# A change to a kernel

A Trainium2 kernel in raw Bass. Each change is traced through the code before it is run; then its result is given, and at the end why.

## The inputs

From the reference program:

~~~python
D_MODEL = 1024
BATCH = 1
SEQ = 512
DEPTH = 1
DEC_BATCH = 8
DEC_SEQ = 1
PAST_LEN = 2048
PAGE_SIZE = 128
HEAD_DIM = 64
HEADS_A = 8
DILATED_CONFIGS = ((128, 1), (512, 4), (2048, 16))
WINDOW_A = 2048
HEADS_B = 8
KV_HEADS_B = 2
GROUP_B = HEADS_B // KV_HEADS_B
WINDOW_B = 128
BLOCK = 128
ROPE_THETA = 10000.0
NORM_EPS = 1e-6
NEG_INF = -1e30
SCALE = HEAD_DIM ** -0.5
WIDTH_A = HEADS_A * HEAD_DIM
WIDTH_B = HEADS_B * HEAD_DIM
KV_WIDTH_B = KV_HEADS_B * HEAD_DIM
IN_WIDTHS = (WIDTH_A, WIDTH_A, WIDTH_A, WIDTH_B, KV_WIDTH_B, KV_WIDTH_B, D_MODEL, D_MODEL)
D_IN = sum(IN_WIDTHS)
SPLIT_POINTS = tuple(int(v) for v in np.cumsum(IN_WIDTHS)[:-1])
N_KEYS = 128
N_EXPERTS = N_KEYS * N_KEYS
PEER_HEADS = 8
PEER_TOPK = 16
PEER_HALF = 128
PEER_QUERY_DIM = 2 * PEER_HALF
PEER_CHUNK = 128
kernel_name = 'hybrid_dilated_swa_peer_step'
_drawn_inputs = setup_inputs
def setup_inputs(seed: int = 0) -> dict:
    key = jax.random.key(seed)
    ks = jax.random.split(key, 20)
    def nrm(k, shape, scale):
        return jax.random.normal(k, shape, jnp.float32) * scale
    win_a = min(WINDOW_A, PAST_LEN)
    win_b = min(WINDOW_B, PAST_LEN)
    return {
        'x_prompt': nrm(ks[0], (BATCH, SEQ, D_MODEL), 1.0),
        'x_sample': nrm(ks[1], (DEC_BATCH, DEC_SEQ, D_MODEL), 1.0),
        'cache_a_k': nrm(ks[2], (DEPTH, DEC_BATCH, win_a, HEADS_A, HEAD_DIM), 1.0),
        'cache_a_v': nrm(ks[3], (DEPTH, DEC_BATCH, win_a, HEADS_A, HEAD_DIM), 1.0),
        'cache_b_k': nrm(ks[4], (DEPTH, DEC_BATCH, win_b, KV_HEADS_B, HEAD_DIM), 1.0),
        'cache_b_v': nrm(ks[5], (DEPTH, DEC_BATCH, win_b, KV_HEADS_B, HEAD_DIM), 1.0),
        'norm_mix': 1.0 + nrm(ks[6], (DEPTH, D_MODEL), 0.1),
        'w_in': nrm(ks[7], (DEPTH, D_MODEL, D_IN), D_MODEL ** -0.5),
        'w_branch_a': nrm(ks[8], (DEPTH, WIDTH_A, D_MODEL), WIDTH_A ** -0.5),
        'w_branch_b': nrm(ks[9], (DEPTH, WIDTH_B, D_MODEL), WIDTH_B ** -0.5),
        'w_out': nrm(ks[10], (DEPTH, D_MODEL, D_MODEL), D_MODEL ** -0.5),
        'sink_b': nrm(ks[11], (DEPTH, HEADS_B), 0.5),
        'norm_ffn': 1.0 + nrm(ks[12], (DEPTH, D_MODEL), 0.1),
        'w_peer_q': nrm(ks[13], (DEPTH, D_MODEL, PEER_HEADS * PEER_QUERY_DIM), D_MODEL ** -0.5),
        'peer_sub_keys': nrm(ks[14], (DEPTH, 2, N_KEYS, PEER_HALF), PEER_HALF ** -0.5),
        'peer_u': nrm(ks[15], (DEPTH, N_EXPERTS, D_MODEL), D_MODEL ** -0.5),
        'peer_v': nrm(ks[16], (DEPTH, N_EXPERTS, D_MODEL), 0.5),
        'norm_final': 1.0 + nrm(ks[17], (D_MODEL,), 0.1),
    }
def setup_inputs(seed=0):
    import zlib
    import numpy as np
    out = dict(_drawn_inputs(seed))
    spreads = {}
    factors = {'sink_b': 7.301}
    for name, (base, spread) in spreads.items():
        noise = np.random.default_rng([zlib.crc32(name.encode()), seed]).standard_normal(out[name].shape)
        drawn = base * np.exp(spread * noise) if base else spread * noise
        out[name] = __import__('jax').numpy.asarray(drawn.astype(out[name].dtype))
    for name, factor in factors.items():
        out[name] = (out[name] * factor).astype(out[name].dtype)
    return out
~~~

## The kernel

This version passes the check below. Parts that the changes do not touch are left out, as marked.

~~~python
import numpy as np
import concourse.bass as bass
from concourse import mybir
from contextlib import ExitStack
P = 128
D = 1024
KO = D // P
SEQ, DEC, PAST = 512, 8, 2048
TILES = SEQ // P
SAMPLE = TILES
ALL = TILES + 1
HD, HA, HB, KVB = 64, 8, 8, 2
NH = HA + HB
WA, WB, WK = HA * HD, HB * HD, KVB * HD
QA, KA, VA, QB, KB, VB = 0, WA, 2 * WA, 3 * WA, 3 * WA + WB, 3 * WA + WB + WK
ZW = 3 * WA + WB + 2 * WK
# ... lines 17 to 20 left out
CHUNK = 512
NK, PH, TOPK = 128, 8, 16
# ... lines 23 to 26 left out
RECTS_AT = [(a, na, nb, sum(m * n for _, m, n in RECTS[:i])) for i, (a, na, nb) in enumerate(RECTS)]
CAND = sum(m * n for _, m, n in RECTS)
LOW = -3e38
# ... lines 30 to 36 stand in the diff
ROUNDS = (TILES * SLOTS + DEC) // G
UQ = (TILES * SLOTS + DEC) // QUAD
PROMPT_Q = TILES * SLOTS // QUAD
TILE_Q = SLOTS // QUAD
LAGS_FIRST = {"query": 0, "query_out": 0, "score": 1, "score_out": 1, "lists": 2, "sums": 3, "pick": 4, "spread": 5, "weigh": 5,
# ... lines 42 to 45 left out
def layout():
# ... lines 47 to 51 left out
    for i in range(TILES * NH):
        x = i
        t, hd = divmod(i, NH)
# ... lines 55 to 79 left out
            put(x, "sample_pv", 2 * (i - 11))
            put(x, "sample_pv", 2 * (i - 11) + 1)
# ... lines 82 to 89 stand in the diff
        put(d, "out", t, 0)
        put(e, "out", t, 1)
    for t in range(ALL):
# ... lines 93 to 107 left out
        for half in range(2):
# ... lines 109 to 134 left out
for _pieces in PE_PLAN:
    for _piece in _pieces:
# ... lines 137 to 142 stand in the diff
    for s in range(slots):
        b = buffers(s)
        where.append(b)
        before.append(last.get(b))
        filled.append(where.count(b))
        last[b] = s
# ... lines 149 to 152 left out
def hybrid_step_kernel(nc, x_p, x_s, cak, cav, cbk, cbv, g_mix, w_in, w_a, w_b, w_o, sink, g_ffn, w_pq, subk,
# ... lines 154 to 158 left out
    g_scratch = nc.dram_tensor("g_scratch", (DEC, 2 * D), f32).ap()
    hn_scratch = nc.dram_tensor("hn_scratch", (DEC, D), f32).ap()
    with ExitStack() as ctx:
        def sb(name, shape, dt=f32):
            return ctx.enter_context(nc.sbuf_tensor(name, shape, dt))
        KTW, KBTW = (WA // P) * SEQ, KVB * SEQ
        arena = sb("arena", [P, ALL * ZW + KTW + KBTW])
        GT = sb("GT", [P, ALL, 2 * D])
        WR = sb("WR", [P, 16 * D])
        XS = sb("XS", [P, KO * ALL * P])
        PP = sb("PP", [P, 2 * D])
        GF = sb("GF", [P, 2 * D])
        ident = sb("ident", [P, P])
# ... lines 172 to 197 left out
        Z = arena[:, 0:ALL * ZW].rearrange("p (t n) -> p t n", t=ALL)
# ... lines 199 to 201 left out
        w_ring = [WR[:, i * KO * CHUNK:(i + 1) * KO * CHUNK].rearrange("p (k n) -> p k n", k=KO) for i in range(2)]
        qT = arena[:, SAMPLE * ZW:SAMPLE * ZW + D].rearrange("p (k n) -> p k n", k=KO)
        O = arena[:, SAMPLE * ZW + D:SAMPLE * ZW + 2 * D]
        KD = arena[:, SAMPLE * ZW + 2 * D:SAMPLE * ZW + 2 * D + 4 * HD]
        oT = [Z[:, t, 0:D].rearrange("p (k n) -> p k n", k=KO) for t in range(TILES)]
        Pr = PP[:, 0:D].rearrange("p (a n) -> p a n", a=2)
        PrT = PP[:, D:2 * D].rearrange("p (a n) -> p a n", a=2)
# ... lines 209 to 218 left out
        s1 = s0 + 3 * WA + 2 * D
        sS = SA[:, s1:s1 + 5 * 64].rearrange("p (c n) -> p c n", c=5)
# ... lines 221 to 234 stand in the diff
        Ssc = XS[:, D + 512:2 * D].rearrange("p (b c n) -> p b c n", b=2, c=2)
        eF = GF[:, 768:768 + SLOTS]
# ... lines 237 to 249 stand in the diff
        yss, ysum, ystd, yrstd = stats[:, 76:78], stats[:, 78:79], stats[:, 79:80], stats[:, 80:81]
        gsum, grec = stats[:, 82:84], stats[:, 84:86]
        nm_s, den_s, rden_s, es_s = stats[:, 86:88], stats[:, 88:90], stats[:, 92:94], stats[0:64, 94:95]
        epsc = stats[:, 90:91]
        bank = [ctx.enter_context(nc.psum_tensor(f"bank{i}", [P, CHUNK], f32)) for i in range(8)]
        acc = [bank[6:8], bank[2:4]]
        S = {}
        def sem(name):
            S[name] = ctx.enter_context(nc.semaphore(name))
# ... lines 259 to 267 stand in the diff
                  "eV", "vi", "wS", "copies_b"):
# ... lines 269 to 274 stand in the diff
        w_in_v = w_in.rearrange("(k p) n -> p k n", p=P)
        w_a_v = w_a.rearrange("(k p) n -> p k n", p=P)
        w_b_v = w_b.rearrange("(k p) n -> p k n", p=P)
        w_o_v = w_o.rearrange("(k p) n -> p k n", p=P)
        w_pq_v = w_pq.rearrange("(k p) n -> p k n", p=P)
# ... lines 280 to 284 left out
        def filled(eng, *item):
            eng.wait_ge(full[misc_bank(*item)], MISC0 + MISC[item] // 2 + 1)
            return bank[misc_bank(*item)]
        def emptied(eng, *item):
# ... lines 289 to 294 stand in the diff
                sp.dma_start(GT[:, t, 0:D], x_p[t * P:(t + 1) * P, :]).then_inc(S["x_in"], 16)
            sp.wait_ge(S["x_zero"], 1)
            sp.dma_start(GT[0:DEC, SAMPLE, 0:D], x_s).then_inc(S["x_in"], 16)
            sp.dma_start(ident[:, :], ident_d).then_inc(S["id_in"], 16)
            sp.dma_start(gmix[:, :], g_mix.rearrange("(k p) -> p k", p=P), allow_slow_non_contiguous=True).then_inc(S["id_in"], 16)
            sp.dma_start(w_ring[1][:, :, 0:2 * WK], w_in_v[:, :, KB:KB + 2 * WK]).then_inc(S["w_in1"], 16)
            sp.dma_start(w_ring[0], w_in_v[:, :, 0:CHUNK]).then_inc(S["w_in0"], 16)
            sp.dma_start(GF[:, 0:768], masks_d).then_inc(S["const_in"], 16)
            sp.dma_start(GF[:, 768:1408], rope_d).then_inc(S["const_in"], 16)
            sp.dma_start(sbias, sbias_d).then_inc(S["const_in"], 16)
            sp.dma_start(iota[:, :], iota_d.partition_broadcast(P)).then_inc(S["const_in"], 16)
            sp.dma_start(nsink[:, :], sink.partition_broadcast(P)).then_inc(S["const_in"], 16)
            for b in range(DEC):
                sp.dma_start(nsink_bh[b * HB:(b + 1) * HB, :], sink.rearrange("(h o) -> h o", o=1)).then_inc(S["const_in"], 16)
            sp.dma_start(skT[:, :, :], subk.rearrange("c n d -> n c d")).then_inc(S["const_in"], 16)
            def chunk(c):
                sp.dma_start(w_ring[c % 2], w_in_v[:, :, CHUNK_AT[c]:CHUNK_AT[c] + CHUNK]).then_inc(S[f"w_in{c % 2}"], 16)
            def past(k, landed, ca, cb, b):
                sp.dma_start(k[:, 0:WA], ca[b, PAST - P:PAST, :]).then_inc(landed, 16)
                sp.dma_start(k[0:FAR, WA:2 * WA], ca[b, PAST - CHUNK:PAST - P:4, :]).then_inc(landed, 16)
                sp.dma_start(k[0:FAR, 2 * WA:3 * WA], ca[b, 0:PAST - CHUNK:16, :]).then_inc(landed, 16)
# ... lines 316 to 321 left out
            sp.wait_ge(full[2 + SAMPLE], 1)
            chunk(1)
            sp.wait_ge(S["kvzero"], 2)
# ... lines 325 to 336 left out
            sp.dma_start(avs[:, PAST - 1, :], Z[0:DEC, SAMPLE, VA:VA + WA]).then_inc(S["q_out"], 16)
            sp.dma_start(bks[:, P - 1, :], Z[0:DEC, SAMPLE, KB:KB + WK]).then_inc(S["q_out"], 16)
            sp.dma_start(bvs[:, P - 1, :], Z[0:DEC, SAMPLE, VB:VB + WK]).then_inc(S["q_out"], 16)
            sp.wait_ge(S["q_out"], 96)
# ... lines 341 to 343 left out
            sp.wait_ge(full[5], 5)
            chunk(5)
            for t in range(TILES):
                sp.wait_ge(S["rot"], t + 1)
                rows = slice(t * P, (t + 1) * P)
                sp.dma_start(akp[rows, :], Z[:, t, KA:KA + WA]).then_inc(stored[t], 16)
                sp.dma_start(avp[rows, :], Z[:, t, VA:VA + WA]).then_inc(stored[t], 16)
                if t == TILES - 1:
                    sp.dma_start(bkp, Z[:, t, KB:KB + WK]).then_inc(stored[t], 16)
                    sp.dma_start(bvp, Z[:, t, VB:VB + WK]).then_inc(stored[t], 16)
# ... lines 354 to 362 left out
            for b in range(DEC):
                if b >= 3:
                    sp.wait_ge(S["sO"], b - 2)
                past(vals[b % 3], S[f"v_in{b % 3}"], cav, cbv, b)
                present(vals[b % 3], S[f"v_in{b % 3}"], avs, bvs, b)
# ... lines 368 to 429 stand in the diff
            sp.wait_ge(S["y_out"], 16 * ALL)
            for t in range(TILES):
                sp.wait_ge(stored[t], 32 if t < TILES - 1 else 64)
# ... lines 433 to 435 left out
        def _(pool):
            nc.gpsimd.memset(GT[:, SAMPLE, 0:D], 0.0).then_inc(S["x_zero"], 1)
            nc.gpsimd.memset(epsc, EPS).then_inc(S["eps"], 1)
            nc.gpsimd.memset(WM[:, :, :], 0.0).then_inc(S["eps"], 1)
            nc.gpsimd.memset(kv[0], 0.0).then_inc(S["kvzero"], 1)
            nc.gpsimd.memset(kv[1], 0.0).then_inc(S["kvzero"], 1)
            pool.wait_ge(S["w_in0"], 16)
# ... lines 443 to 459 left out
            def fetch_u(s):
# ... lines 461 to 464 left out
                if s == 0:
                    filled(pool, "out", 0, 1, 0)
                if U_OLD[s] is not None:
                    pool.wait_ge(S["u_used"], U_OLD[s] + 1)
                pool.nop(nofuse=True)
# ... lines 470 to 478 stand in the diff
                    pool.wait_ge(S["v_used"], V_OLD[s] // G + 1)
                pool.nop(nofuse=True)
                gather(V[V_AT[s]], pv, expert_v(s), v_landed[V_AT[s]])
# ... lines 482 to 492 left out
        def _(act):
            act.wait_ge(S["x_in"], XLOADS)
# ... lines 495 to 498 left out
            act.wait_ge(S["stat"], ALL)
            nc.scalar.activation(std, ss, ACT.Sqrt, bias=epsc, scale=1.0 / D).then_inc(S["std"], 1)
            for m in range(ALL):
                act.wait_ge(full[2 + m], 1)
                nc.scalar.activation(Z[:, m, KB:KB + 2 * WK], bank[2 + m][:, 0:2 * WK], ACT.Copy).then_inc(free[2 + m], 1)
            for c in range(4):
                for m in Z_ORDER:
                    act.wait_ge(full[2 + m], 2 + c)
                    nc.scalar.activation(Z[:, m, CHUNK_AT[c]:CHUNK_AT[c] + CHUNK], bank[2 + m][:, :], ACT.Copy)\
                        .then_inc(free[2 + m], 1)
            def evac(dst, *item, blocks=4, cols=P):
                b = filled(act, *item)
                nc.scalar.activation(dst, b[:, 0:blocks * P].rearrange("p (k n) -> p k n", n=P)[:, :, 0:cols], ACT.Copy)\
                    .then_inc(free[misc_bank(*item)], 1)
            def exp_scores(t, hd):
                n = (t + 1) * P if hd < HA else min(t + 1, 2) * P
                act.wait_ge(free[hd % 2], nth(t, hd) + 1)
                nc.scalar.activation(Pr[:, hd % 2, 0:n], Pr[:, hd % 2, 0:n], ACT.Exp, bias=nm[:, hd:hd + 1], scale=-1.0,
# ... lines 517 to 526 stand in the diff
                act.wait_ge(S["u_used"], TOPK * (n + 1))
# ... lines 528 to 533 left out
            for pieces in PLAN:
                for stage, *at in pieces:
# ... lines 536 to 547 left out
                    elif stage == "turn_w":
                        n = at[0]
                        act.wait_ge(S["w"], n + 1)
                        if n >= 2:
                            act.wait_ge(S["diag"], 2 * n - 2)
# ... lines 553 to 598 left out
                    elif stage == "square":
# ... lines 600 to 604 left out
                        nc.scalar.activation(junk if t >= 2 else XS[:, 0:D], resid[t], ACT.Square, accum_out=hss).then_inc(S["hstat"], 1)
# ... lines 606 to 624 left out
                    elif stage == "finish" and at[1] == 0:
                        t = at[0]
# ... lines 627 to 633 stand in the diff
                        act.wait_ge(S["ysum"], at[0] + 1)
# ... lines 635 to 637 left out
        def _(pe):
            pe.wait_ge(S["id_in"], 32)
            def transpose_x(m):
                pe.wait_ge(S["xs"], m + 1)
                for half in range(2):
                    if m:
                        pe.wait_ge(free[half], m)
# ... lines 645 to 647 left out
                    last.then_inc(full[half], 1)
            transpose_x(0)
            for m in range(ALL):
                if m + 1 < ALL:
                    transpose_x(m + 1)
                pe.wait_ge(free[0], m + 1)
                pe.wait_ge(free[1], m + 1)
                pe.wait_ge(S["w_in1"], 16)
# ... lines 656 to 658 left out
                last.then_inc(full[2 + m], 1)
            for c in range(4):
                pe.wait_ge(S[f"w_in{c % 2}"], 16 * (c // 2 + 1 + c % 2))
                for m in Z_ORDER:
                    pe.wait_ge(free[2 + m], 1 + c)
# ... lines 664 to 666 left out
                    last.then_inc(full[2 + m], 1)
            def take(*item):
                i = MISC[item]
                pe.wait_ge(free[4 + i % 2], MISC0 + i // 2)
# ... lines 671 to 678 left out
            def score(t, hd):
                lo, hi = span(t, hd)
                h = hd % 8
                r = slice(HD * (h % 2), HD * (h % 2) + HD)
                pe.wait_ge(free[hd % 2], nth(t, hd))
                keys = KT[r, h // 2, lo * P:hi * P] if hd < HA else KBT[r, h // 4, lo * P:hi * P]
                nc.tensor.matmul(bank[hd % 2][:, 0:(hi - lo) * P], qT[r, (hd // 8) * 4 + h // 2, :], keys,
                                 start=True, stop=True).then_inc(full[hd % 2], 1)
# ... lines 687 to 707 stand in the diff
                if b == 0:
                    pe.wait_ge(free[6], 6)
                    emptied(pe, "sample_turn", 0)
# ... lines 711 to 720 left out
                last.then_inc(S["sO"], 1)
            def quad(q):
                v = q - LAG
                if not 0 <= v < UQ:
                    return
                t = v // TILE_Q
# ... lines 727 to 736 stand in the diff
                    emptied(pe, "out", t, 1, 0)
                    for c in range(2):
                        nc.tensor.matmul(b[c][0:n, :], ident[0:n, 0:n], resid[t][0:n, c * CHUNK:(c + 1) * CHUNK],
# ... lines 740 to 751 left out
                pe.wait_ge(S["diag"], v // 2 + 1)
# ... lines 753 to 763 left out
            for pieces in PE_PLAN:
                for stage, *at in pieces:
# ... lines 766 to 799 left out
                    elif stage == "post":
                        t = at[0]
                        pe.wait_ge(S["onorm"], 2 * t + 2)
# ... lines 803 to 816 left out
                    elif stage == "sample_turn":
                        pe.wait_ge(S["sW"], 2)
                        b, landed = take("sample_turn", 0)
                        for c in range(5):
                            last = nc.tensor.transpose(b[:, c * 64:(c + 1) * 64], sP[:, c * P:(c + 1) * P], ident[0:64, 0:64])
                        last.then_inc(landed, 1)
                    elif stage == "sample_pv":
                        sampled(at[0])
# ... lines 825 to 831 stand in the diff
                            emptied(pe, "post", t, 0)
                            emptied(pe, "post", t, 1)
                        outs = oT[t] if t < TILES else oTs
# ... lines 835 to 841 stand in the diff
                        t = at[0]
                        n = P if t < TILES else DEC
                        pe.wait_ge(S["merged"], 2 * MIX_ORDER[t] + 2)
                        for half in range(2):
                            b, landed = take("merged", t, half)
                            for k in range(4):
                                col = (4 * half + k) * P
                                last = nc.tensor.transpose(b[:, k * P:k * P + n], gate_a[t][0:n, col:col + P], ident[0:n, 0:n])
                            last.then_inc(landed, 1)
# ... lines 851 to 862 stand in the diff
                        t = at[0]
                        pe.wait_ge(S["hn"], t + 1)
                        transposes(hidden[t][:, 0:CHUNK], 4, "hidden", t, 0)
                        transposes(hidden[t][:, CHUNK:D], 4, "hidden", t, 1)
                    elif stage == "query":
# ... lines 868 to 882 stand in the diff
                        t, h = at
                        emptied(pe, "query", t, h, 0)
# ... lines 885 to 888 left out
                    elif stage == "sample_turn_lists":
                        pe.wait_ge(S["gated"], ALL * PH)
                        for i, src in enumerate((eF, gate_all[:, SAMPLE % 2, :])):
                            b, landed = take("sample_turn_lists", i)
                            nc.tensor.transpose(b[:, 0:P], src, ident[:, :]).then_inc(landed, 1)
        @block.vector
        def _(dve):
# ... lines 896 to 905 left out
            for t in range(ALL):
                V_.tensor_scalar(GT[:, t, D:2 * D], GT[:, t, 0:D], rstd[:, t:t + 1], None, ALU.mult).then_inc(S["xs"], 1)
            dve.wait_ge(S["id_in"], 32)
            for m in range(ALL):
                for half in range(2):
                    dve.wait_ge(full[half], m + 1)
                    V_.tensor_tensor(xT[:, 4 * half:4 * half + 4, m * P:(m + 1) * P],
                                     bank[half][:, :].rearrange("p (k n) -> p k n", k=4),
                                     gmix[:, 4 * half:4 * half + 4].unsqueeze(2).to_broadcast([P, 4, P]), ALU.mult)\
                        .then_inc(free[half], 1)
            for e in range(G):
                mark(V_.tensor_copy(idG[R * e:R * e + R, :], ident[R * e:R * e + R, R * e:R * e + R]))
            dve.wait_ge(S["const_in"], CONSTS)
            mark(V_.tensor_scalar(nsink[:, :], nsink[:, :], -1.0, None, ALU.mult))
            mark(V_.tensor_scalar(nsink_bh[:, :], nsink_bh[:, :], -1.0, None, ALU.mult))
            def rotate(t):
                dve.wait_ge(free[2 + t], 5)
# ... lines 923 to 934 left out
                dve.sem_inc(S["rot_s" if t == SAMPLE else "rot"], 1)
            for t in Z_ORDER:
                rotate(t)
            dve.wait_ge(S["q_out"], 96)
            def scored(t, hd):
                lo, hi = (0, t + 1) if hd < HA else (max(t - 1, 0), t + 1)
                n = (hi - lo) * P
# ... lines 942 to 948 stand in the diff
            def normalise(t, br):
                hs = slice(8 * br, 8 * br + 8)
                if br:
                    for i in range(2):
                        dve.wait_ge(free[i], nth(t, NH - 2 + i) + 1)
                    mark(V_.tensor_tensor(es, nm[:, 8:16], nsink[:, :], ALU.subtract))
                    settle()
                    dve.sem_inc(S["es_in"], 1)
                    dve.wait_ge(S["es_out"], t + 2)
                    mark(V_.tensor_tensor(den[:, 8:16], den[:, 8:16], es, ALU.add))
                    settle()
                else:
                    dve.wait_ge(S["probs"], NH * t + 8)
                    if t:
                        filled(dve, "post", t - 1, 0)
                        filled(dve, "post", t - 1, 1)
# ... lines 965 to 975 stand in the diff
                dve.wait_ge(S[f"q_in{b % 2}"], 16 * (b // 2 + 1))
# ... lines 977 to 991 left out
            def sample_soft():
# ... lines 993 to 1002 left out
                dve.sem_inc(free[misc_bank("sample_soft", 0)], 1)
                dve.sem_inc(free[misc_bank("sample_soft", 1)], 1)
# ... lines 1005 to 1125 left out
            def weights(n):
                dve.wait_ge(S["gelu"], n + 1)
                dve.wait_ge(S["gated"], n + 1)
                if n == 8:
                    dve.wait_ge(stored[3], 64)
                if n >= 16:
                    dve.wait_ge(S["wS"], n - 15)
                h = n % PH
                V_.tensor_tensor(wq[n % 16], gelus[:, n % 4, :], gate_all[:, n // PH % 2, h * TOPK:(h + 1) * TOPK], ALU.mult)\
                    .then_inc(S["w"], 1)
# ... lines 1136 to 1143 stand in the diff
                                 wS[:, n % 2, 8 * half:8 * half + 8].unsqueeze(2).to_broadcast([P, 8, R]), ALU.mult)\
                    .then_inc(S["diag"], 1)
            for pieces in PLAN:
                for stage, *at in pieces:
# ... lines 1148 to 1155 left out
                    elif stage == "turned":
# ... lines 1157 to 1159 left out
                        for c in range(2):
                            V_.tensor_copy(KD.rearrange("p (g c d) -> p g c d", g=KVB, c=2)[:, :, c, :],
                                           Z[:, t, KB:KB + WK].rearrange("p (g d) -> p g d", g=KVB)).then_inc(S["kd"], 1)
                    elif stage == "first":
                        scored(at[0], 0)
# ... lines 1165 to 1174 stand in the diff
                        sample_qk(at[0])
                    elif stage == "sample_soft":
# ... lines 1177 to 1181 left out
                    elif stage == "branches":
# ... lines 1183 to 1188 left out
                        for br, g in enumerate((ga, gb)):
                            b = filled(dve, "branches", t, c, br)
                            V_.tensor_tensor(g, g, b[0:n, :], ALU.mult).then_inc(free[misc_bank("branches", t, c, br)], 1)
                        emptied(dve, "branches", t, c, 0)
                        emptied(dve, "branches", t, c, 1)
                        V_.tensor_tensor(ga, ga, gb, ALU.add).then_inc(S["merged"], 1)
# ... lines 1195 to 1201 stand in the diff
                    elif stage == "norm":
                        t = at[0]
                        dve.wait_ge(S["hstd"], t + 1)
                        if t == 0:
                            dve.wait_ge(S["gffn_in"], 16)
# ... lines 1207 to 1226 left out
                    elif stage == "finish" and at[1] == 2:
# ... lines 1228 to 1230 left out
                        if t == 0:
                            dve.wait_ge(S["gfin_in"], 16)
# ... lines 1233 to 1292 left out
~~~

## The check

Each version is built for the chip and then run in the instruction-level simulator with its race detector on. The run must end, and the outputs must be finite and agree with the reference within bounds. A version can fail by a data race, a semaphore race, a deadlock, NaN or inf, wrong values, a read of memory that it has not written, or a refusal by the build. The simulator fills memory that was never written with NaN and refuses most reads of bytes that still belong to an earlier tile.

## Change 1, to the kernel above

~~~diff
--- before.py
+++ after.py
@@ -30,7 +30,7 @@
 FAR = 96
 QUAD = 4
 GATES = 4 * ALL
-SLOT0, LAG = 31, 36
+SLOT0, LAG = 31, 11
 G = 2
 R = P // G
 NHEADS = TILES * PH
@@ -82,8 +82,8 @@
         elif i == 15:
             put(x, "sample_own")
     put(SLOT0 + 34, "post", TILES - 1)
-    for t, (a, b, c, d, e) in {0: (19, 20, 21, 21, 22), 1: (33, 34, 35, 35, 36), 2: (50, 51, 52, 52, 53),
-                               SAMPLE: (56, 57, 58, 58, 59), 3: (67, 68, 69, 69, 70)}.items():
+    for t, (a, b, c, d, e) in {0: (19, 20, 21, 21, 22), 1: (33, 34, 35, 35, 36), 2: (66, 67, 68, 73, 74),
+                               SAMPLE: (68, 69, 70, 75, 76), 3: (70, 71, 72, 77, 78)}.items():
         put(a, "branches", t, 0)
         put(b, "branches", t, 1)
         put(c, "merged", t)
@@ -137,6 +137,8 @@
         for _j in range(USES.get(_piece[0], 0)):
             MISC[_piece + (_j,)] = len(MISC)
 MISC0 = 5
+BATCHES = ((0,), (1,), (2, SAMPLE, 3))
+BATCH = {t: i for i, ts in enumerate(BATCHES) for t in ts}
 MIX_ORDER = {t: i for i, t in enumerate((0, 1, 2, SAMPLE, 3))}
 def ring(slots, buffers):
     where, filled, before, last = [], [], [], {}
@@ -221,14 +223,16 @@
         sP = SA[0:64, s1 + 320:s1 + 320 + 640]
         sPT = SA[:, s0:s0 + 320].rearrange("p (c n) -> p c n", c=5)
         vals = kv + [SA[:, s0 + 320:s0 + 320 + KVW]]
-        w_ab = WR[:, 0:8 * D].rearrange("p (k n) -> p k n", k=8)
-        w_out = WR[:, 8 * D:16 * D].rearrange("p (k n) -> p k n", k=KO)
+        w_mix = w_ring
         mT = oT + [KD[:, 0:KO * DEC].rearrange("p (k n) -> p k n", k=KO)]
         gate_a = [GT[:, t, 0:D] for t in range(TILES)] + [Z[:, 1, 0:D]]
-        gate_b = [GT[:, t, D:2 * D] for t in range(TILES)] + [Z[:, 2, 0:D]]
+        gate_b = [GT[:, t, D:2 * D] for t in range(TILES)] + [Z[:, 2, D:2 * D]]
         hidden, resid = gate_a, gate_b
         w_q0 = GT[:, SAMPLE, :].rearrange("p (k n) -> p k n", k=KO)
-        w_q = WR[:, :].rearrange("p (k n) -> p k n", k=KO)
+        wide = [WR[:, j * 2 * D:(j + 1) * 2 * D] for j in range(4)] + [arena[:, ALL * ZW:ALL * ZW + 2 * D], PP[:, :]]
+        w_q = [w_q0] + [a.rearrange("p (k n) -> p k n", k=KO) for a in wide]
+        w_q7 = [a.rearrange("p (k n) -> p k n", k=4) for a in (arena[:, ALL * ZW + 2 * D:ALL * ZW + 3 * D],
+                                                               arena[:, SAMPLE * ZW:SAMPLE * ZW + D])]
         gfin, gffn = Z[:, 3, D:2 * D], GF[:, D:2 * D]
         hnT = XS[:, 0:D].rearrange("p (k n) -> p k n", k=KO)
         qpT = XS[:, D:D + 512].rearrange("p (b c n) -> p b c n", b=2, c=2)
@@ -237,13 +241,12 @@
         topv = GF[:, 896:960].rearrange("p (b c k) -> p b c k", b=2, c=2)
         topi = GF[:, 960:1024].bitcast(u32).rearrange("p (b c k) -> p b c k", b=2, c=2)
         U = [XS[:, (2 + j) * D:(3 + j) * D] for j in range(3)] + [Z[:, 0, 0:D]]
-        V = [arena[:, ALL * ZW + j * D:ALL * ZW + (j + 1) * D] for j in range(3)] + [PP[:, 0:D], PP[:, D:2 * D]]
-        V += [Z[:, t, D:2 * D] for t in range(3)]
-        diag = [Z[:, SAMPLE, j * 512:j * 512 + 8 * R].rearrange("p (s c) -> p s c", s=8) for j in range(2)]
+        V = [WR[:, (8 + j) * D:(9 + j) * D] for j in range(8)]
+        diag = [Z[:, j, QB:QB + 8 * R].rearrange("p (s c) -> p s c", s=8) for j in range(2)]
         wq = [Z[:, 2 + n // 8, 2 * D + n % 8 * TOPK:2 * D + (n % 8 + 1) * TOPK] for n in range(16)]
         eVu = [Z[:, t, 2 * D:2 * D + SLOTS].bitcast(u32) for t in range(2)]
         hbc = [WR[:, j * D:(j + 1) * D] for j in range(DEC)]
-        junk = O
+        junk, yjunk = O, [Z[:, c, VA:VA + CHUNK] for c in range(2)]
         ss, std, rstd = stats[:, 0:5], stats[:, 5:10], stats[:, 10:15]
         nm, den, rden, es = stats[:, 16:32], stats[:, 32:48], stats[:, 48:64], stats[:, 64:72]
         hss, hstd, hrstd = stats[:, 72:73], stats[:, 73:74], stats[:, 74:75]
@@ -259,9 +262,9 @@
             return S[name]
         full = [sem(f"full{i}") for i in range(8)]
         free = [sem(f"free{i}") for i in range(8)]
-        for n in ("x_in", "const_in", "w_in0", "w_in1", "wab_in", "wout_in", "wq_in0", "wq_in1", "wq_in2", "wq_in3", "wq0_in", "gffn_in", "gfin_in",
+        for n in ("x_in", "const_in", "w_in0", "w_in1", "ab_in0", "ab_in1", "out_in0", "out_in1", "wq0_in", "gffn_in", "gfin_in",
                   "x_zero", "copies", "stat", "std", "rstd", "xs", "rot", "rot_s", "probs", "pv", "onorm", "merged",
-                  "x_again", "dve", "kvzero", "q_out", "kv_in0", "kv_in1", "q_in0", "q_in1", "v_in0", "v_in1", "v_in2",
+                  "dve", "kvzero", "q_out", "kv_in0", "kv_in1", "q_in0", "q_in1", "v_in0", "v_in1", "v_in2",
                   "qk", "sP", "sE", "sW", "sO", "sT", "hn", "hstat", "hstd", "u_used", "v_used", "gelu", "w", "diag",
                   "ystat", "ysum", "ystd", "y_out", "gexp_in", "gexp", "chosen", "listed", "gated", "y_ready", "hn_out",
                   "id_in", "es_in", "es_out", "sg", "swm", "tT", "kd", "eps", "g_out", "ga_in", "gb_in",
@@ -269,6 +272,8 @@
             sem(n)
         stored = [sem(f"stored{t}") for t in range(TILES)]
         u_landed = [sem(f"u_landed{j}") for j in range(UR)]
+        wq_in = [sem(f"wq_in{h}") for h in range(PH)]
+        x_again_in = [sem(f"x_again{t}") for t in range(ALL)]
         v_landed = [sem(f"v_landed{j}") for j in range(VR)]
         hb_in = [sem(f"hb_in{b}") for b in range(DEC)]
         block = ctx.enter_context(nc.Block())
@@ -289,6 +294,10 @@
             eng.wait_ge(free[misc_bank(*item)], MISC0 + MISC[item] // 2 + 1)
         def nth(t, hd):
             return 5 + 8 * t + hd // 2
+        def turn_at(t, hd):
+            return (2 + hd % 2, 5 + hd // 2) if t == 0 else (2, 13 + NH * (t - 1) + hd)
+        def values_at(t, br):
+            return (6 + br, 5 * (1 - br)) if t == 0 else (3, 13 + 2 * (t - 1) + br)
         @block.sync
         def _(sp):
             for t in range(TILES):
@@ -368,62 +377,87 @@
                 if b == 2:
                     sp.wait_ge(S["sW"], 2)
                     sp.dma_start(gffn, g_ffn.partition_broadcast(P)).then_inc(S["gffn_in"], 16)
-            filled(sp, "gate", GATES - ALL - 1, 0)
-            sp.dma_start(w_ab[:, 0:4, :], w_a_v).then_inc(S["wab_in"], 16)
-            filled(sp, "gate", GATES - 1, 0)
-            sp.dma_start(w_ab[:, 4:8, :], w_b_v).then_inc(S["wab_in"], 16)
-            sp.wait_ge(S["sO"], DEC)
-            sp.dma_start(w_out, w_o_v).then_inc(S["wout_in"], 16)
+            def branch_weights(batch, c):
+                if batch == 0:
+                    filled(sp, "gate", GATES - 1 - (1 - c) * ALL, 0)
+                else:
+                    filled(sp, "out", BATCHES[batch - 1][-1], c, 0)
+                cols = slice(c * CHUNK, (c + 1) * CHUNK)
+                sp.dma_start(w_mix[c][:, 0:4, :], w_a_v[:, :, cols]).then_inc(S[f"ab_in{c}"], 16)
+                sp.dma_start(w_mix[c][:, 4:8, :], w_b_v[:, :, cols]).then_inc(S[f"ab_in{c}"], 16)
+            def out_weights(batch, c):
+                filled(sp, "branches", BATCHES[batch][-1], c, 1)
+                sp.dma_start(w_mix[c], w_o_v[:, :, c * CHUNK:(c + 1) * CHUNK]).then_inc(S[f"out_in{c}"], 16)
+            def query_weights(n):
+                if n:
+                    filled(sp, "query", (n - 1) // PH, (n - 1) % PH, 0)
+                h = n % PH
+                sp.dma_start(w_q0, w_pq_v[:, :, 2 * h * P:(2 * h + 2) * P]).then_inc(S["wq0_in"], 16)
+            def x_again(t):
+                sp.wait_ge(S["merged"], 2 * MIX_ORDER[t] + 2)
+                n = P if t < TILES else DEC
+                sp.dma_start(gate_b[t][0:n, :], x_p[t * P:(t + 1) * P, :] if t < TILES else x_s).then_inc(x_again_in[t], 16)
+            def kept_weights(h):
+                sp.dma_start(w_q[h], w_pq_v[:, :, 2 * h * P:(2 * h + 2) * P]).then_inc(wq_in[h], 16)
+            branch_weights(0, 0)
+            branch_weights(0, 1)
             emptied(sp, "gate", GATES - ALL, 0)
             sp.dma_start(g_scratch, GT[0:DEC, SAMPLE, :]).then_inc(S["g_out"], 16)
             sp.wait_ge(S["g_out"], 16)
-            def query_weights(n):
-                if n:
-                    filled(sp, "query", (n - 1) // PH, (n - 1) % PH, 0)
-                sp.dma_start(w_q0, w_pq_v[:, :, 2 * (n % PH) * P:(2 * (n % PH) + 2) * P]).then_inc(S["wq0_in"], 16)
-            def x_again(t):
-                sp.wait_ge(S["merged"], 2 * MIX_ORDER[t] + 2)
-                n = P if t < TILES else DEC
-                sp.dma_start(gate_b[t][0:n, :], x_p[t * P:(t + 1) * P, :] if t < TILES else x_s).then_inc(S["x_again"], 16)
             query_weights(0)
+            out_weights(0, 0)
+            out_weights(0, 1)
             x_again(0)
+            branch_weights(1, 0)
+            branch_weights(1, 1)
             query_weights(1)
             query_weights(2)
             query_weights(3)
+            out_weights(1, 0)
+            out_weights(1, 1)
             x_again(1)
             query_weights(4)
-            filled(sp, "out", 1, 1, 0)
+            branch_weights(2, 0)
+            branch_weights(2, 1)
             sp.dma_start(gate_a[SAMPLE][0:DEC, :], g_scratch[:, 0:D]).then_inc(S["ga_in"], 16)
-            for h in range(5, PH + 1):
-                query_weights(h)
-            x_again(2)
-            filled(sp, "out", 2, 1, 0)
+            for n in range(5, PH + 5):
+                query_weights(n)
+            sp.wait_ge(S["onorm"], 2 * TILES)
             sp.dma_start(gate_b[SAMPLE][0:DEC, :], g_scratch[:, D:2 * D]).then_inc(S["gb_in"], 16)
-            query_weights(PH + 1)
-            x_again(SAMPLE)
-            for h in range(2, 5):
-                query_weights(PH + h)
-            sp.wait_ge(S["onorm"], 2 * TILES)
             sp.wait_ge(stored[3], 64)
             sp.dma_start(gfin, g_fin.partition_broadcast(P)).then_inc(S["gfin_in"], 16)
+            x_again(2)
+            query_weights(PH + 5)
+            x_again(SAMPLE)
+            query_weights(PH + 6)
+            out_weights(2, 0)
+            out_weights(2, 1)
             x_again(3)
-            for h in range(5, PH):
-                query_weights(PH + h)
+            kept_weights(5)
+            kept_weights(6)
+            for half in range(2):
+                sp.dma_start(w_q7[half], w_pq_v[:, 4 * half:4 * half + 4, 14 * P:16 * P]).then_inc(wq_in[7], 16)
+            query_weights(PH + 7)
+            filled(sp, "query", 1, PH - 1, 0)
+            kept_weights(0)
+            filled(sp, "out", 3, 0, 0)
+            kept_weights(1)
+            kept_weights(2)
             filled(sp, "out", 3, 1, 0)
-            for c in range(4):
-                sp.dma_start(w_q[:, :, c * CHUNK:(c + 1) * CHUNK], w_pq_v[:, :, c * CHUNK:(c + 1) * CHUNK]).then_inc(S[f"wq_in{c}"], 16)
+            kept_weights(3)
+            kept_weights(4)
             def answer(t):
                 sp.wait_ge(S["y_ready"], t + 1)
                 sp.dma_start(y_p[t * P:(t + 1) * P, :], resid[t]).then_inc(S["y_out"], 16)
             answer(0)
+            answer(1)
             sp.wait_ge(S["hn"], ALL)
             sp.dma_start(hn_scratch, hidden[SAMPLE][0:DEC, :]).then_inc(S["hn_out"], 16)
-            answer(1)
+            answer(2)
             sp.wait_ge(S["hn_out"], 16)
             filled(sp, "query", SAMPLE, PH - 1, 0)
             for b in range(DEC):
                 sp.dma_start(hbc[b], hn_scratch[b, :].partition_broadcast(P)).then_inc(hb_in[b], 16)
-            answer(2)
             answer(3)
             sp.wait_ge(S["y_ready"], ALL)
             sp.dma_start(y_s, resid[SAMPLE][0:DEC, :]).then_inc(S["y_out"], 16)
@@ -470,9 +504,7 @@
                 gather(U[U_AT[s]], pu, expert(s), u_landed[U_AT[s]])
             def fetch_v(s):
                 if s == 0:
-                    pool.wait_ge(S["onorm"], 2 * TILES)
-                    for t in range(3):
-                        pool.wait_ge(stored[t], 32)
+                    pool.wait_ge(S["sO"], DEC)
                 if s < TILES * SLOTS and s % TOPK == 0:
                     pool.wait_ge(S["vi"], s // TOPK + 1)
                 if V_OLD[s] is not None:
@@ -517,10 +549,11 @@
                                      accum_out=den[:, hd:hd + 1]).then_inc(S["probs"], 1)
             def turn_out(t, hd):
                 n = (t + 1) * P if hd < HA else min(t + 1, 2) * P
-                act.wait_ge(full[2 + hd % 2], nth(t, hd) + 1)
+                i, use = turn_at(t, hd)
+                act.wait_ge(full[i], use + 1)
                 if hd >= 2 or t:
                     act.wait_ge(S["pv"], NH * t + hd - 1)
-                nc.scalar.activation(PrT[:, hd % 2, 0:n], bank[2 + hd % 2][:, 0:n], ACT.Copy).then_inc(free[2 + hd % 2], 1)
+                nc.scalar.activation(PrT[:, hd % 2, 0:n], bank[i][:, 0:n], ACT.Copy).then_inc(free[i], 1)
             def gelu(n):
                 if n >= 4:
                     act.wait_ge(S["w"], n - 3)
@@ -627,7 +660,7 @@
                         n, b = (P if t < TILES else DEC), acc[t % 2]
                         act.wait_ge(S["v_used"], SLOTS // G * (t + 1) if t < TILES else ROUNDS)
                         for c in range(2):
-                            nc.scalar.activation(junk[0:n, c * CHUNK:(c + 1) * CHUNK], b[c][0:n, :], ACT.Square,
+                            nc.scalar.activation(yjunk[c][0:n, :], b[c][0:n, :], ACT.Square,
                                                  accum_out=yss[0:n, c:c + 1]).then_inc(S["ystat"], 1)
                     elif stage == "finish" and at[1] == 1:
                         n = P if at[0] < TILES else DEC
@@ -687,21 +720,22 @@
             def turn(t, hd):
                 lo, hi = span(t, hd)
                 pe.wait_ge(S["probs"], t * NH + hd + 1)
-                pe.wait_ge(free[2 + hd % 2], nth(t, hd))
+                i, use = turn_at(t, hd)
+                pe.wait_ge(free[i], use)
                 for k in range(hi - lo):
-                    last = nc.tensor.transpose(bank[2 + hd % 2][:, k * P:(k + 1) * P], Pr[:, hd % 2, k * P:(k + 1) * P], ident[:, :])
-                last.then_inc(full[2 + hd % 2], 1)
+                    last = nc.tensor.transpose(bank[i][:, k * P:(k + 1) * P], Pr[:, hd % 2, k * P:(k + 1) * P], ident[:, :])
+                last.then_inc(full[i], 1)
             def values(t, hd):
                 lo, hi = span(t, hd)
                 h = hd % 8
-                if hd == 0:
-                    pe.wait_ge(free[6], 5 + t + (t >= 1))
-                elif hd == HA and t:
-                    pe.wait_ge(free[7], t)
-                pe.wait_ge(free[2 + hd % 2], nth(t, hd) + 1)
+                i, use = values_at(t, hd // 8)
+                if hd % 8 == 0 and use:
+                    pe.wait_ge(free[i], use)
+                turned, n = turn_at(t, hd)
+                pe.wait_ge(free[turned], n + 1)
                 at = VA + h * HD if hd < HA else VB + (h // 4) * HD
                 for k in range(hi - lo):
-                    last = nc.tensor.matmul(bank[6 + hd // 8][:, h * HD:(h + 1) * HD], PrT[:, hd % 2, k * P:(k + 1) * P],
+                    last = nc.tensor.matmul(bank[i][:, h * HD:(h + 1) * HD], PrT[:, hd % 2, k * P:(k + 1) * P],
                                             Z[:, lo + k, at:at + HD], start=(k == 0), stop=(k == hi - lo - 1))
                 last.then_inc(S["pv"], 1)
             def sampled(b):
@@ -727,10 +761,11 @@
                 b, n = acc[t % 2], (P if t < TILES else DEC)
                 if v % TILE_Q == 0:
                     if t == 0:
-                        pe.wait_ge(S["onorm"], 2 * TILES)
+                        pe.wait_ge(free[6], 7)
+                        pe.wait_ge(free[7], 1)
                     elif t == 1:
-                        for i in range(2):
-                            pe.wait_ge(free[2 + i], nth(TILES, 0))
+                        pe.wait_ge(free[2], 13 + NH * (TILES - 1))
+                        pe.wait_ge(free[3], 13 + 2 * (TILES - 1))
                     else:
                         pe.wait_ge(S["y_ready"], t - 1)
                     emptied(pe, "out", t, 0, 0)
@@ -825,7 +860,7 @@
                     elif stage == "branches":
                         t, c = at
                         n = P if t < TILES else DEC
-                        pe.wait_ge(S["wab_in"], 32)
+                        pe.wait_ge(S[f"ab_in{c}"], 32 * (BATCH[t] + 1))
                         if t == SAMPLE:
                             pe.wait_ge(S["sT"], 1)
                         else:
@@ -835,7 +870,7 @@
                         for br in range(2):
                             b, landed = take("branches", t, c, br)
                             for k in range(4):
-                                last = nc.tensor.matmul(b[0:n, :], outs[:, 4 * br + k, :], w_ab[:, 4 * br + k, c * CHUNK:(c + 1) * CHUNK],
+                                last = nc.tensor.matmul(b[0:n, :], outs[:, 4 * br + k, :], w_mix[c][:, 4 * br + k, :],
                                                         start=(k == 0), stop=(k == 3))
                             last.then_inc(landed, 1)
                     elif stage == "merged":
@@ -851,12 +886,12 @@
                     elif stage == "out":
                         t, c = at
                         n = P if t < TILES else DEC
-                        pe.wait_ge(S["wout_in"], 16)
+                        pe.wait_ge(S[f"out_in{c}"], 16 * (BATCH[t] + 1))
                         emptied(pe, "merged", t, 0)
                         emptied(pe, "merged", t, 1)
                         b, landed = take("out", t, c, 0)
                         for k in range(KO):
-                            last = nc.tensor.matmul(b[0:n, :], mT[t][:, k, 0:n], w_out[:, k, c * CHUNK:(c + 1) * CHUNK],
+                            last = nc.tensor.matmul(b[0:n, :], mT[t][:, k, 0:n], w_mix[c][:, k, :],
                                                     start=(k == 0), stop=(k == KO - 1))
                         last.then_inc(landed, 1)
                     elif stage == "hidden":
@@ -868,15 +903,15 @@
                         t, h = at
                         if t <= 1:
                             pe.wait_ge(S["wq0_in"], 16 * (PH * t + h + 1))
-                        elif t == 2 and h % 2 == 0:
-                            pe.wait_ge(S[f"wq_in{h // 2}"], 16)
+                        elif t == 2:
+                            pe.wait_ge(wq_in[h], 16 if h < PH - 1 else 32)
                         emptied(pe, "hidden", t, 0)
                         emptied(pe, "hidden", t, 1)
                         b, landed = take("query", t, h, 0)
                         for c in range(2):
                             for k in range(KO):
-                                weights = w_q0[:, k, c * P:(c + 1) * P] if t <= 1 else w_q[:, k, (2 * h + c) * P:(2 * h + c + 1) * P]
-                                last = nc.tensor.matmul(b[:, c * P:(c + 1) * P], weights, hnT[:, k, :],
+                                weights = w_q0[:, k, :] if t <= 1 else w_q[h][:, k, :] if h < PH - 1 else w_q7[k // 4][:, k % 4, :]
+                                last = nc.tensor.matmul(b[:, c * P:(c + 1) * P], weights[:, c * P:(c + 1) * P], hnT[:, k, :],
                                                         start=(k == 0), stop=(k == KO - 1))
                         last.then_inc(landed, 1)
                     elif stage == "score":
@@ -942,7 +977,8 @@
                 mask = maskA[:, 4 * P - n:4 * P] if hd < HA else maskB[:, 2 * P - n:2 * P]
                 dve.wait_ge(full[hd % 2], nth(t, hd) + 1)
                 if hd >= 2 or t:
-                    dve.wait_ge(full[2 + hd % 2], nth(t, hd))
+                    i, use = turn_at(t, hd - 2) if hd >= 2 else turn_at(t - 1, NH - 2 + hd)
+                    dve.wait_ge(full[i], use + 1)
                 V_.tensor_tensor_reduce(out=Pr[:, hd % 2, 0:n], in0=bank[hd % 2][:, 0:n], in1=mask, scale=-SCALE,
                                         scalar=3e38 if hd < HA else nsink[:, hd - HA:hd - HA + 1],
                                         op0=ALU.add, op1=ALU.min, accum_out=nm[:, hd:hd + 1]).then_inc(free[hd % 2], 1)
@@ -965,11 +1001,12 @@
                 mark(V_.reciprocal(rden[:, hs], den[:, hs]))
                 settle()
                 dve.wait_ge(S["pv"], NH * t + 8 * br + 8)
+                i, _ = values_at(t, br)
                 V_.tensor_tensor(O[:, br * CHUNK:(br + 1) * CHUNK].rearrange("p (h d) -> p h d", d=HD),
-                                 bank[6 + br][:, :].rearrange("p (h d) -> p h d", d=HD),
+                                 bank[i][:, :].rearrange("p (h d) -> p h d", d=HD),
                                  rden[:, hs].unsqueeze(2).to_broadcast([P, 8, HD]), ALU.mult).then_inc(S["onorm"], 1)
                 dve.wait_ge(S["onorm"], 2 * t + br + 1)
-                dve.sem_inc(free[6 + br], 1)
+                dve.sem_inc(free[i], 1)
             def sample_qk(b):
                 k, q = kv[b % 2], qbc[b % 2]
                 dve.wait_ge(S[f"kv_in{b % 2}"], 96 * (b // 2 + 1))
@@ -1136,8 +1173,6 @@
             def diagonals(n, half):
                 m = 2 * n + half
                 dve.wait_ge(S["wS"], n + 1)
-                if m == 0:
-                    dve.wait_ge(S["onorm"], 2 * TILES)
                 if m >= 2:
                     dve.wait_ge(S["v_used"], 8 * (m - 1) // G)
                 V_.tensor_tensor(diag[m % 2], idG[:, :].unsqueeze(1).to_broadcast([P, 8, R]),
@@ -1165,10 +1200,10 @@
                         scored(at[0], 1)
                     elif stage == "att":
                         t, hd = at
+                        if hd == HA + 1:
+                            normalise(t, 0)
                         if hd + 2 < NH:
                             scored(t, hd + 2)
-                        if hd == 9:
-                            normalise(t, 0)
                     elif stage == "end":
                         normalise(at[0], 1)
                     elif stage == "sample_qk":
@@ -1195,7 +1230,7 @@
                     elif stage == "out":
                         t, c = at
                         n = P if t < TILES else DEC
-                        dve.wait_ge(S["x_again"], 16 * (MIX_ORDER[t] + 1))
+                        dve.wait_ge(x_again_in[t], 16)
                         b = filled(dve, "out", t, c, 0)
                         r = resid[t][0:n, c * CHUNK:(c + 1) * CHUNK]
                         V_.tensor_tensor(r, r, b[0:n, :], ALU.add).then_inc(free[misc_bank("out", t, c, 0)], 1)
~~~

### Trace

1. Hunks in order.
- LAG goes from 36 to 11. Branches, merged and out for tiles 2, SAMPLE and 3 move to slots 66–78.
- BATCHES and BATCH are added.
- `w_mix` is w_ring. `gate_b[SAMPLE]` moves to Z[2, D:2D]. `w_q` and `w_q7` get scattered homes. V moves to WR[8D:16D], diag to Z[0..1, QB], and `yjunk` to Z[0..1, VA].
- Semaphores: per-chunk ab_in and out_in, per-head wq_in, per-tile x_again.
- `turn_at` and `values_at` are new: for t≥1, turns use bank 2 and values use bank 3.
- The SP weight order is rewritten.
- `fetch_v` waits on sO. quad waits on banks 6/7, later 2/3. The first diagonal drops its onorm wait.
- DVE calls `normalise(t,0)` before `scored(t,11)`.

2. Addresses. KO*CHUNK = 4096 = 4D, so w_ring covers WR[0:8D] and V covers WR[8D:16D], which are disjoint. KTW+KBTW = 2048+1024 = 3D. `w_q[5]` takes 2D of that, and `w_q7[0]` takes the last 1024 columns (4×256). PP is 2D, holding `w_q[6]` as 8×256. `w_q7[1]` is the old qT, 1024 columns. O starts at D, so it does not overlap. In Z, VA is 1024:1536, QB is 1536:2048 and KB is 2048:2176. yjunk (512), diag (8*64 = 512) and eVu (128) sit side by side.

3. Bank 2 counts. The projections give 5. Tile 0 even heads use 5..12, leaving 13. t=1 hd=0 uses 13, t=2 hd=0 uses 29, and t=3 hd=15 uses 60, leaving 61. quad for t=1 waits `13 + NH*(TILES-1)` = 61. Bank 3: tile 0 odd heads end at 13, values use 13..18, and the total is 19; quad waits 13+6 = 19. These agree.

4. Banks 6/7. Bank 6 has 5 from the projections, and tile 0 branch 0 makes 6. `pe.wait_ge(free[6], 6)` opens the sample, and the old tile 1 wait `5 + t + (t >= 1)` was 7, so the sample adds one. quad t=0 waits 7. Bank 7 has one release, from tile 0 branch 1, and quad waits 1. After that, `values_at` sends t≥1 to bank 3, so acc[0] is not shared with attention. Tile 1 quads, on banks 2/3, wait for the final attention counts. The bank collision suspicion closes on those waits.

5. Does DVE's wait for the turn still name the right event? t=0, hd=2: turn_at(0,0) = (2,5), wait 6, which is the first turn. t=1, hd=1: turn_at(0,15) = (3,12), wait full[3]≥13. t=2, hd=0: turn_at(1,14) = (2,27), wait 28. Each is the transpose that read the same Pr half.

6. Bank 3 holds both branches of one tile in turn, so can PE and DVE lock? values(t,8) waits free[3] ≥ 14 at t=1, which comes from normalise(1,0). That needs probs 8 and pv 8, both from heads 0..7. In the old order scored(t,11) came first and could need a score queued behind values(t,8); `if hd == HA + 1: normalise(t, 0)` now runs before it. scored(t,10) still precedes normalise, so score(t,10) must be queued on PE before values(t,8). Those PE lines are left out. Nothing printed shows a cycle.

7. Accumulation in bank 3. Each head runs `start=(k == 0)` over its own 64 columns and finishes before the next head begins. The Trainium skill's PSUM page says such a start clears bits for the whole bank, not data, so completed heads keep their sums.

8. V's first write is guarded by `pool.wait_ge(S["sO"], DEC)`. The old w_out load put its bytes in this same half of WR behind the same wait, and sO is raised by the sample's last PV matmuls. The removed stored waits belonged to the old V in Z[t, D:2D].

9. diag[0..1] overlays QB of tiles 0 and 1 without an onorm wait. Those queries are turned into qT before their tile's scores; DVE waits on those scores through full[0/1] before a diagonal. No store reads QB. yjunk overlays VA of tiles 0/1, which tile 3's values still read. `finish` first waits v_used ≥ 64: v=31 runs at q=42, about 73 if quad q sits at slot SLOT0+q, and attention ends near 65. PE raises v_used after those values matmuls, so this closes.

10. `gate_b[SAMPLE]` overwrites VA of tile 2 after onorm 8, and no stored[2] wait stands beside it. The avp store reads those bytes. ACT's post evacuation writes Z[2, 0:D], which contains KA, so it has to follow the stores of that tile. SP has also waited for query 1,3, whose bank turn comes after that evacuation. The explicit stored[2] wait is in left-out lines, if anywhere. A small risk remains.

11. Weight reloads. Branch batch 1 waits out(0,c). Out batch 0 waits branches(0,c,1), the second branch of that chunk. Batch 2 waits out(1,c), and its out load waits branches(3,c,1), the last of (2, SAMPLE, 3). PE counts: ab_in 32, 64, 96 and out_in 16, 32, 48, each batch ordered behind the previous readers. `w_q[1..2]` wait out(3,0), `w_q[3..4]` wait out(3,1), and `w_q[0]` waits query(1,7). `w_q[5..7]` come after onorm 8, which implies the last KT, qT and PrT reads. hbc overwrites `w_q[1..4]` only after query(SAMPLE,7). Head 7 waits 32 for its two loads.

12. SP order as a deadlock question. out_weights(2,0) stands behind query_weights(14), which waits query(1,5). PE meets out(2,0) at slot 73, so query(1,5) must be earlier in PE's plan. The query slots are left out. Heads appear to be three slots apart. The old SP order put query(1,0) before x_again(SAMPLE), used at slot 58, and query(1,3) before x_again(3), used at 69. That places query(1,5) near 71–75, so the printed lines do not settle it. gb similarly needs query(1,3) before branches SAMPLE at 68. The spread from merged at 68–72 to out at 73–78 fits this order, but is not proof.

13. Later SP order. answer(2) now stands after hn ALL and before hbc. y_ready 3 follows tile 2's last quad, v=95 at q=106, about 137 on the same slot estimate, ahead of the sample's gathers near 159. answer(3) follows hbc. No cycle is seen.

14. Weighing. Counts, spans and readers agree wherever they are printed. The riskiest new access is attention values in bank 3 shared by both branches, closed by `pe.wait_ge(free[i], use)` with normalise moved first. Remaining doubts are a hang from SP order at query(1,5) against out(2,0), then a race on Z[2, VA]. The forecast is a pass.

Verdict before the run: it passes the check (chance of passing: 73 in 100).

### Result

The version passed the check. It also gave the right result on a Trainium2 chip.

## Why change 1 passed

A near version failed with a semaphore race:

~~~text
SemaphoreRace: DVE (I-13443) waits for semaphore $139 x_again >= 64, which can be met by SP (I-301) (incremented it to 64) and also by SP (I-309) (incremented it to 80): on hardware the wait may pass after either.
~~~

From that version to this one:

~~~diff
--- before.py
+++ after.py
@@ -265,5 +265,5 @@
         for n in ("x_in", "const_in", "w_in0", "w_in1", "ab_in0", "ab_in1", "out_in0", "out_in1", "wq0_in", "gffn_in", "gfin_in",
                   "x_zero", "copies", "stat", "std", "rstd", "xs", "rot", "rot_s", "probs", "pv", "onorm", "merged",
-                  "x_again", "dve", "kvzero", "q_out", "kv_in0", "kv_in1", "q_in0", "q_in1", "v_in0", "v_in1", "v_in2",
+                  "dve", "kvzero", "q_out", "kv_in0", "kv_in1", "q_in0", "q_in1", "v_in0", "v_in1", "v_in2",
                   "qk", "sP", "sE", "sW", "sO", "sT", "hn", "hstat", "hstd", "u_used", "v_used", "gelu", "w", "diag",
                   "ystat", "ysum", "ystd", "y_out", "gexp_in", "gexp", "chosen", "listed", "gated", "y_ready", "hn_out",
@@ -274,4 +274,5 @@
         u_landed = [sem(f"u_landed{j}") for j in range(UR)]
         wq_in = [sem(f"wq_in{h}") for h in range(PH)]
+        x_again_in = [sem(f"x_again{t}") for t in range(ALL)]
         v_landed = [sem(f"v_landed{j}") for j in range(VR)]
         hb_in = [sem(f"hb_in{b}") for b in range(DEC)]
@@ -396,5 +397,5 @@
                 sp.wait_ge(S["merged"], 2 * MIX_ORDER[t] + 2)
                 n = P if t < TILES else DEC
-                sp.dma_start(gate_b[t][0:n, :], x_p[t * P:(t + 1) * P, :] if t < TILES else x_s).then_inc(S["x_again"], 16)
+                sp.dma_start(gate_b[t][0:n, :], x_p[t * P:(t + 1) * P, :] if t < TILES else x_s).then_inc(x_again_in[t], 16)
             def kept_weights(h):
                 sp.dma_start(w_q[h], w_pq_v[:, :, 2 * h * P:(2 * h + 2) * P]).then_inc(wq_in[h], 16)
@@ -1230,5 +1231,5 @@
                         t, c = at
                         n = P if t < TILES else DEC
-                        dve.wait_ge(S["x_again"], 16 * (MIX_ORDER[t] + 1))
+                        dve.wait_ge(x_again_in[t], 16)
                         b = filled(dve, "out", t, c, 0)
                         r = resid[t][0:n, c * CHUNK:(c + 1) * CHUNK]
~~~

The place where it could most easily have broken is the reload of the residual. Tiles 2, SAMPLE and 3 are now one batch: merged at 68, 70, 72, out at 73–78. `x_again(t)` waits only `2 * MIX_ORDER[t] + 2` on `merged`. For tile 3 that is 10, which DVE's `branches` stages for tile 3, at slots 70 and 71, supply before DVE reaches the SAMPLE out at 75. Before the change, tile 3's branches, where DVE raises `merged`, stood at 67–68 and SAMPLE's out at 58–59, so DVE's program order put its wait for 64 ahead of the `merged` counts that released tile 3's load. That protected the shared counter.

With the new order, one shared `x_again` lets SP raise it to 80 while DVE still waits for 64, which is the message: SP I-301 or I-309 can meet the wait of DVE I-13443. I-301 is likely the SAMPLE load and I-309 tile 3's.

`x_again_in = [sem(f"x_again{t}") for t in range(ALL)]` with `dve.wait_ge(x_again_in[t], 16)` gives each counter one 16-step load, so one increment alone can meet each wait. The rule comes from the message. The Trainium skill's DMA page supports it: two DMAs in flight on one semaphore can pass a wait before the first has landed.

The trace in hindsight. The forecast was right. The bank and weight recounts of steps 3–6 and 11 carried it, but the place where the near version broke was only listed in step 1 ("per-tile x_again") and never tested. Recounted: bank 2 ends at 61, bank 3 at 19, query_weights(14) waits query(1,5), and hbc covers `w_q[1..4]`.

Step 12 rested on a guess about left-out query slots ("near 71–75"), steps 6 and 10 on left-out PE and wait lines, and step 9 did not test the avp stores of VA against `yjunk`. The pass settles the hang doubt for this build, and shows no race reported on Z[2, VA]; the correct chip run adds one good result without proving that order.

To carry over. When a change groups tiles so that several loads can be issued before their consumer's first wait, recheck every cumulative DMA semaphore: a later load's increment must be ordered after the earlier wait or after the increments that wait counted, or the wait must take the total of the loads in flight, as head 7's 32 for its two loads does, or each load can have its own semaphore.
